# A change to a kernel

A Trainium2 kernel in raw Bass. Each change is traced through the code before it is run; then its result is given, and at the end why.

## The inputs

From the reference program:

~~~python
D_MODEL = 1024
BATCH = 1
SEQ = 256
DEPTH = 2
CHUNK = 64
Q_BLOCK = 128
HEAD_DIM = 64
N_HEADS_FOX = 6
N_HEADS_SB = 5
N_HEADS_DSA = 5
W_FOX = N_HEADS_FOX * HEAD_DIM
W_SB = N_HEADS_SB * HEAD_DIM
W_DSA = N_HEADS_DSA * HEAD_DIM
KV_LATENT = 128
N_IDX_HEADS = 4
IDX_DIM = 64
TOPK_MAX = 256
ROPE_THETA = 500000.0
ROPE_DIM = HEAD_DIM // 4
D_FF = 2816
N_BRANCH = 3
EPS = 1e-6
D_IN = 3 * W_FOX + N_HEADS_FOX + 3 * W_SB + W_DSA + KV_LATENT + N_IDX_HEADS * IDX_DIM + IDX_DIM + N_IDX_HEADS + N_BRANCH * D_MODEL
SWA_Q_HEADS = 8
SWA_KV_HEADS = 2
SWA_WINDOW = 128
MOBA_HEADS = 8
MOBA_BLOCK = 256
MOBA_TOPK = 3
MOBA_Q_CHUNK = 32
D_FF_2 = 4 * D_MODEL
ROPE_THETA_2 = 10000.0
NORM_EPS = 1e-6
NEG_INF = -1e30
SWA_Q_W = SWA_Q_HEADS * HEAD_DIM
SWA_KV_W = SWA_KV_HEADS * HEAD_DIM
MOBA_W = MOBA_HEADS * HEAD_DIM
IN_SPLITS = [SWA_Q_W, SWA_KV_W, SWA_KV_W, MOBA_W, MOBA_W, MOBA_W, D_MODEL, D_MODEL]
IN_W = int(sum(IN_SPLITS))
_drawn_inputs = setup_inputs
def setup_inputs(seed=0):
    out = dict(first_inputs(seed))
    for name, value in second_inputs(seed + 1).items():
        if name != "x":
            out[name + "_2"] = value
    return out
def setup_inputs(seed=0):
    import zlib
    import numpy as np
    out = dict(_drawn_inputs(seed))
    spreads = {}
    factors = {'g_kv_latent': 7.096,
     'g_idx_k': 3.031,
     'g_ffn2': 4.048,
     'g_final': 2.805,
     'rms_mix_2': 8.0,
     'q_norm_swa_2': 8.0,
     'k_norm_swa_2': 8.0,
     'q_norm_moba_2': 8.0,
     'k_norm_moba_2': 8.0,
     'swa_sinks_2': 8.0}
    for name, (base, spread) in spreads.items():
        noise = np.random.default_rng([zlib.crc32(name.encode()), seed]).standard_normal(out[name].shape)
        drawn = base * np.exp(spread * noise) if base else spread * noise
        out[name] = __import__('jax').numpy.asarray(drawn.astype(out[name].dtype))
    for name, factor in factors.items():
        out[name] = (out[name] * factor).astype(out[name].dtype)
    return out
~~~

## The kernel

This version passes the check below. Parts that the changes do not touch are left out, as marked.

~~~python
from contextlib import ExitStack
import numpy as np
import concourse.bass as bass
from concourse import mybir
ALU = mybir.AluOpType
ACT = mybir.ActivationFunctionType
AX = mybir.AxisListType
F32 = mybir.dt.float32
F32R = mybir.dt.float32r
I32 = mybir.dt.int32
P = 128
SEQ, D, LAYERS = 256, 1024, 2
NT = SEQ // P
KD = D // P
HD = 64
EPS = 1e-6
SCALE = HD ** -0.5
# ... lines 18 to 22 left out
FF1 = 2816 // P
FOX, SB, DSA, IDX = 6, 5, 5, 4
ROPE1 = 8
BRANCH1, BRANCH2 = 3, 2
YT1 = 9
# ... lines 28 to 31 left out
YT2 = 8
# ... lines 33 to 36 left out
OUT = [(16, 8), (16, 8), (16, 0)]
# ... lines 38 to 40 left out
SLOTS1 = [(16, 8)] * FF1 + PROJ1 + GATE1 + UP1 + OUT + [(16, 8)] * FF1
SLOTS2 = PROJ2 + GATE2 + UP2 + OUT + [(8, 8)] * FF2
assert len(SLOTS1) % 2 == 0 and len(SLOTS2) % 2 == 0
UP_BANKS = (4, 6, 0, 2)
# ... lines 45 to 55 stand in the diff
P2_G, P2_BADA, P2_QK, P2_SINK, P2_END = 0, 16, 64, 320, 328
# ... lines 57 to 64 left out
class LayerSems:
    def __init__(self, sem, parity):
        def one(name):
            return sem(f"{name}_{parity}")
# ... lines 69 to 82 left out
        self.turned = one("turned")
# ... lines 84 to 86 left out
        self.scores_ready = one("scores_ready")
# ... lines 88 to 100 stand in the diff
        self.forget_rows_ready = one("forget_rows_ready")
# ... lines 102 to 104 left out
        self.gate_copied = one("gate_copied")
        self.gates_ready = one("gates_ready")
        self.up_taken = one("up_taken")
        self.merged_sum = one("merged_sum")
# ... lines 109 to 115 stand in the diff
        self.ada_hi_ready = one("ada_hi_ready")
# ... lines 117 to 124 left out
class Walk:
    def __init__(self, slots, n0, count, group, groups_before):
        self.tiles = [(n, kind, i, i == slots[n][kind] - 1)
                      for n in range(n0, n0 + count) for kind in (0, 1) for i in range(slots[n][kind])]
        self.group = group
        self.mark = []
        g = groups_before
        for e in range(group - 1, len(self.tiles), group):
            n, kind, _, end = self.tiles[e]
            if end:
                self.mark.append(("ab"[kind], parts_before(slots, kind, n + 1)))
            else:
                g += 1
                self.mark.append(("g", g))
        self.groups_after = g
class Count:
    def __init__(self, eng, sem):
        self.eng, self.sem, self.n, self.loop = eng, sem, 0, None
# ... lines 143 to 150 left out
    def also(self, ins):
        ins.then_inc(self.sem, 1)
        self.n += 1
def feed_forward_steps(eng, tiles, step, chain=None):
# ... lines 155 to 157 left out
    before = chain.n if chain else 0
# ... lines 159 to 166 left out
        chain.loop = None
        chain.n = before + per * turns
# ... lines 169 to 171 left out
def schedule1():
    items = [("ckv", 0), ("kv", 0), ("sb", 0), ("sb", 1), ("turn", 0), ("turn", 1), ("sb", 2), ("sb", 3)]
    items += [("idx", h) for h in range(IDX)]
    items += [("turn", 2), ("turn", 3)]
    items += [("fox", h) for h in range(FOX)]
    items += [("sb", 4)] + [("dsa", h) for h in range(DSA)]
    return items
def schedule2():
    items = [("turn", 0), ("turn", 1), ("swa", 0), ("swa", 1), ("turn", 2)]
    items += [("swa", h) for h in range(2, SWA)] + [("turn", h) for h in range(3, 7)]
    items += [("moba", h) for h in range(MOBA)]
    return items
# ... lines 184 to 189 left out
    parts = []
    for g, at in enumerate(GATE_TICKS[blk]):
# ... lines 192 to 199 left out
HEADS = ("fox", "sb", "dsa", "swa", "moba")
# ... lines 201 to 203 left out
# ... lines 204 to 209 stand in the diff
def count_upto(items, tick, what):
    return sum(1 for x in items[:tick + 1] if x and what(x[0]))
def build(nc, a):
    with ExitStack() as ctx:
        start = 16512
        at = [start]
        def put(name, shape, dt=F32, where=None):
            size = int(np.prod(shape[1:])) * 4
            off = at[0] if where is None else where
            t = nc.alloc_sbuf_tensor_at(name, shape, dt, offset=off)
            if where is None:
                at[0] = off + (size + 31) // 32 * 32
            return t
# ... lines 223 to 227 left out
        hhi, hlo = hboth[:, :, 0, :], hboth[:, :, 1, :]
# ... lines 229 to 234 left out
        rstd = put("rstd", [P, 64])
# ... lines 236 to 247 left out
        mid = at[0] = (at[0] + 127) // 128 * 128
        apart = (mid + 74752 + 511) // 512 * 512
# ... lines 250 to 259 left out
        up_low = put("up_low_products", [P, 2, 2, SEQ], F32, mid + 17408 + (KD + 3 * ADA_CHUNKS) * ADA * 4)
# ... lines 261 to 270 stand in the diff
        kvv = put("latent_k_v", [P, NT, P])
        fsp = put("forget_softplus", [P, 3, NT, FOX])
# ... lines 273 to 276 left out
        iscore = put("index_scores", [P, 384])
        selmask = put("selection_mask", [P, 384])
        top8 = put("top_eight", [P, 8])
# ... lines 280 to 308 stand in the diff
            return consts[:, c:c + 384]
        ps = ctx.enter_context(nc.psum_tensor("psum", [P, 8, 512], F32))
        def sem(name):
            return ctx.enter_context(nc.semaphore(name))
        land = [[sem(f"landed_{k}{u}") for u in range(2)] for k in "ab"]
        lo_ready = [sem("low_a_ready"), sem("low_b_ready")]
        layer_open = sem("layer_open")
        params_in, ada_in = [sem("params_in_0"), sem("params_in_1")], [sem("ada_in_0"), sem("ada_in_1")]
        small_in, x_in = sem("small_in"), [sem("x_in_0"), sem("x_in_1")]
        rope_in, ident_in, consts_in = sem("rope_in"), sem("identity_in"), sem("constants_in")
# ... lines 319 to 325 stand in the diff
# ... lines 326 to 328 left out
        def now():
            return sets[layer_at[0] % 2]
# ... lines 331 to 339 left out
        SL = {1: SLOTS1, 2: SLOTS2}
# ... lines 341 to 347 left out
        def _(sp):
# ... lines 349 to 354 left out
            def first_load():
                half = TA * P // 2
                src = a["w1_ffn_a_a"]
                sp.dma_start(raw[0][:, 0, 0:half], src[0, 0, :, 0:half]).then_inc(first_in, 16)
                sp.dma_start(raw[0][:, 0, half:2 * half], src[0, 0, :, half:2 * half]).then_inc(land[0][0], 16)
# ... lines 360 to 366 stand in the diff
                for l in range(LAYERS):
# ... lines 368 to 411 left out
        def _(pool):
# ... lines 413 to 449 left out
            for k in range(2 * LAYERS):
# ... lines 451 to 460 left out
# ... lines 461 to 466 stand in the diff
                eng.wait_ge(layer_open, layer_at[0])
        def turn_list(blk, order):
            return [[(i, source(blk, i), 64 if (blk, i) == (1, 6) else P) for i in pair] for pair in order]
# ... lines 470 to 480 stand in the diff
# ... lines 481 to 483 left out
        TURNED = {1: lambda i: (tt1[:, i, :], SCALE if i >= 4 else 1.0),
# ... lines 485 to 491 left out
        def _(pe):
            state = {}
            def mm3(out, l_hi, l_lo, r_hi, r_lo, start, stop):
                pe.matmul(out, l_hi, r_hi, start=start, stop=False, skip_group_check=True)
                pe.matmul(out, l_hi, r_lo, start=False, stop=False, skip_group_check=True)
                return pe.matmul(out, l_lo, r_hi, start=False, stop=stop, skip_group_check=True)
# ... lines 498 to 519 left out
            def hold(bank, count):
                for _ in range(count):
                    pe.matmul(ps[:, bank, 3 * P:4 * P], ident, ident, start=True, stop=True, skip_group_check=True)
# ... lines 523 to 723 left out
            def item_scores(blk, items, tick):
# ... lines 725 to 742 left out
                bank = SCORE_BANKS[tick % 2]
# ... lines 744 to 750 stand in the diff
                    m = pe.matmul(ps[:, bank, SEQ + P:2 * SEQ], f[1], consts[:, C_U:C_U + P], start=False, stop=True,
                                  skip_group_check=True)
# ... lines 753 to 762 left out
            def item_turn(blk, items, tick):
# ... lines 764 to 770 stand in the diff
                for b in range(3):
# ... lines 772 to 801 stand in the diff
                    pe.wait_ge(now().gain_copied, 2)
                for tick in range(len(items) + TURN_LAG + 1):
                    for g, part in gate_parts(blk, tick):
                        gate_tile(l, blk, walk, g, part)
                    if tick < len(items) and items[tick]:
# ... lines 807 to 842 stand in the diff
# ... lines 843 to 874 left out
            for blk in (1, 2):
                for l in range(LAYERS):
                    enter_layer(LAYERS * (blk - 1) + l)
                    state.clear()
                    if blk == 1:
# ... lines 880 to 883 left out
                        project_rows(l, 1, FF1, 2, 0)
# ... lines 885 to 892 stand in the diff
                    else:
# ... lines 894 to 897 left out
# ... lines 898 to 905 stand in the diff
        def _(act):
# ... lines 907 to 909 left out
            def seen(s, name, k=1):
                state[name] = state.get(name, 0) + k
                act.wait_ge(s, state[name])
# ... lines 913 to 1066 left out
            def project_rows(l, blk, n0, pairs, pairs_before, during={}):
                for pair in range(pairs_before, pairs_before + pairs):
# ... lines 1069 to 1071 left out
                    for kind in (0, 1):
                        w = (512, 256)[kind]
                        for t in range(NT):
                            g = 4 * pair + 2 * kind + t
                            if t == NT - 1:
                                mark = ("ab"[kind], parts_before(SL[blk], kind, n + 2))
# ... lines 1078 to 1084 stand in the diff
                                out = tok2[:, t, c:c + w]
# ... lines 1086 to 1141 left out
            def item_copy(blk, items, tick):
                if tick < 0 or tick >= len(items) or not items[tick] or items[tick][0] not in HEADS:
# ... lines 1144 to 1151 stand in the diff
                late = QK_LATE if blk == 1 else 0
# ... lines 1153 to 1156 left out
                act.activation(out, ps[:, g % 2, 0:SEQ], ACT.Copy, scale=scale).then_inc(now().gate_copied, 1)
            def gate_tanh(blk, f):
                n = BRANCH1 if blk == 1 else BRANCH2
                g = (g1 if blk == 1 else g2)[:, f * n:(f + 1) * n, :].rearrange("p a b -> p (a b)")
# ... lines 1161 to 1168 stand in the diff
                    for g in gates_of(blk, tick):
# ... lines 1170 to 1178 left out
            def token_exp_log():
                act.wait_ge(now().tok_ask, 1)
                chain(act.activation(fsp[:, 1, :, :], fsp[:, 1, :, :], ACT.Exp, scale=-1.0))
                act.activation(fsp[:, 1, :, :], fsp[:, 1, :, :], ACT.Ln, bias=1.0).then_inc(now().tok_answer, 1)
            def token_rsqrt(width):
                seen(now().ms_ready, "ms")
# ... lines 1185 to 1196 stand in the diff
                split_high(l, blk, 0, n0 + 1)
                gate_tanh(blk, 1)
                split_high(l, blk, 1, n0 + 1)
                for f in (2, 3):
# ... lines 1201 to 1207 stand in the diff
                merged(1)
                split_high(l, blk, 1, n0 + 2)
                gate_tanh(blk, 5)
                merged(2)
                for f in (6, 7):
                    gate_tanh(blk, f)
                merged(3)
                split_high(l, blk, 0, n0 + 3)
                merged(4)
                split_high(l, blk, 1, n0 + 3)
                merged(5)
                merged(6)
                if blk == 1:
                    split_high(l, blk, 0, n0 + 4)
                merged(7)
                if blk == 2:
                    split_high(l, blk, 0, n0 + 4)
                act.preload_act_table_set("natural_log_exp_and_others")
                for n in range(n0 + 3, n0 + 6):
                    split_high(l, blk, 1, n + 1)
                    if n < n0 + 5:
                        split_high(l, blk, 0, n + 2)
# ... lines 1230 to 1236 left out
            for blk in (1, 2):
                for l in range(LAYERS):
# ... lines 1239 to 1244 left out
                    if blk == 1:
# ... lines 1246 to 1249 left out
                        project_rows(l, 1, FF1, 2, 0)
# ... lines 1251 to 1257 stand in the diff
                    else:
# ... lines 1259 to 1266 left out
# ... lines 1267 to 1273 stand in the diff
                        feed_forward(l, 2, 18, FF2, 1, {1: lambda: gain_row(2, 0), 2: lambda: gain_row(3, 1)})
        @block.vector
        def _(dve):
# ... lines 1277 to 1279 left out
            def seen(s, name, k=1):
                state[name] = state.get(name, 0) + k
                dve.wait_ge(s, state[name])
# ... lines 1283 to 1393 left out
            def feed_forward(l, blk, n0, tiles, gates, extra={}):
# ... lines 1395 to 1398 left out
                def step(j, p, turn):
# ... lines 1400 to 1480 left out
# ... lines 1481 to 1487 stand in the diff
                    if n0 and turn is None and j == (tiles - 2 if gates == 2 else tiles - 1):
# ... lines 1489 to 1518 left out
            def gain_diagonals(g0, h):
# ... lines 1520 to 1522 left out
                dve.tensor_tensor(diag[:, :, :], ident.unsqueeze(1).broadcast_to([P, 4, P]),
                                  cols.unsqueeze(2).broadcast_to([P, 4, P]), ALU.mult).then_inc(now().diag_ready, 1)
            def row_splits(l, blk, n0, pair):
# ... lines 1526 to 1528 left out
# ... lines 1529 to 1536 stand in the diff
# ... lines 1537 to 1551 left out
            def item_early(blk, items, tick):
# ... lines 1553 to 1580 left out
                elif kind == "ckv":
                    dve.wait_ge(now().prep_copied, 1)
                    for r in (slice(32, 64), slice(96, P)):
                        dve.tensor_tensor(frow[r, :], ps[r, bank, SEQ:2 * SEQ], frow[r, :].bitcast(F32),
                                          ALU.subtract).then_inc(now().forget_rows_ready, 1)
                elif kind == "idx":
# ... lines 1587 to 1593 stand in the diff
# ... lines 1594 to 1596 left out
            def item_late(items, tick):
# ... lines 1598 to 1601 left out
                dve.wait_ge(now().log_ready, count_upto(items, tick, lambda k: k == "sb"))
# ... lines 1603 to 1605 left out
# ... lines 1606 to 1637 stand in the diff
# ... lines 1638 to 1649 left out
            def rotate1(v, heads):
                h = v.rearrange("p t (h d) -> p t h d", d=HD)
                r = consts[:, C_ROPE:C_ROPE + 32].rearrange("p (t c d) -> p t c d", t=NT, c=2)
                shape = [P, NT, heads, ROPE1]
                cos = r[:, :, 0, :].unsqueeze(2).broadcast_to(shape)
                sin = r[:, :, 1, :].unsqueeze(2).broadcast_to(shape)
                rotate(h[:, :, :, 0:ROPE1], h[:, :, :, ROPE1:2 * ROPE1], cos, sin,
                       [rope_tmp[:, i, :, 0:heads, :] for i in range(4)])
# ... lines 1658 to 1664 stand in the diff
                    chain(dve.tensor_reduce(ms[:, 2 + t:3 + t], iscore[:, P:P + HD], AX.X, ALU.add))
# ... lines 1666 to 1678 stand in the diff
                chain(dve.tensor_tensor(fsp[:, 1, :, :], fsp[:, 1, :, :], fsp[:, 2, :, :], ALU.subtract))
# ... lines 1680 to 1682 left out
                dve.tensor_copy(fcol[:, :, :, 0:FOX],
# ... lines 1684 to 1699 stand in the diff
                rotate1(kvv[:, :, 0:HD], 1)
                chain.also(dve.tensor_copy(dup1[:, :, 1, 0:HD], kvv[:, :, 0:HD]))
                dve.tensor_copy(dup1[:, :, 1, HD:2 * HD], kvv[:, :, 0:HD]).then_inc(now().tokens_ready, 1)
# ... lines 1703 to 1754 left out
            TOKEN_WORK = {
                1: {3: tokens1_latent,
                    12: lambda: top_rounds(0, 2), 13: lambda: top_rounds(0, 2), 14: lambda: top_rounds(0, 2),
                    15: lambda: top_rounds(0, 2), 16: lambda: top_rounds(1, 2), 17: lambda: top_rounds(1, 2),
# ... lines 1759 to 1774 stand in the diff
                def merged_low(f):
                    dve.wait_ge(now().merged_high, f + 1)
                    dve.tensor_tensor(hlo[:, f, :], msum[:, f % 2, :], hhi[:, f, :].bitcast(F32),
                                      ALU.subtract).then_inc(now().merged_ready, 1)
# ... lines 1779 to 1861 left out
            for blk in (1, 2):
                for l in range(LAYERS):
# ... lines 1864 to 1878 left out
                    if blk == 1:
# ... lines 1880 to 1882 left out
                        norm(lambda k: g(8 + k), after=lambda: (keep_ada(l, 0, now()), split_low(l, 1, 1, FF1),
                                                                       split_low(l, 1, 0, FF1 + 1)))
# ... lines 1885 to 1891 stand in the diff
                        pending_ada = (l, 1, now())
                    else:
# ... lines 1894 to 1896 left out
# ... lines 1897 to 1903 stand in the diff
# ... lines 1904 to 1909 left out
    def pad(w, rows=None, cols=None):
# ... lines 1911 to 1931 left out
    w, at, cut = inputs["w_in"], 0, {}
    for key, n in (("qa", 384), ("ka", 384), ("va", 384), ("fa", FOX), ("qb", 320), ("kb", 320), ("vb", 320),
                   ("qc", 320), ("ckv", 128), ("qi", 256), ("ki", 64), ("wi", IDX), ("gates", 3 * D)):
# ... lines 1935 to 2021 left out
~~~

## The check

Each version is built for the chip and then run in the instruction-level simulator with its race detector on. The run must end, and the outputs must be finite and agree with the reference within bounds. A version can fail by a data race, a semaphore race, a deadlock, NaN or inf, wrong values, a read of memory that it has not written, or a refusal by the build. The simulator fills memory that was never written with NaN and refuses most reads of bytes that still belong to an earlier tile. The race detector takes semaphore waits and drains, with what follows from them, as order. Queue order serves between TensorE's matmuls and transposes, except in the row-tile case below; on another engine it does not order a compute instruction's write after an earlier compute instruction's read, whatever the distance. It also counts as data races, when nothing orders them, two engines on one PSUM bank and 32-partition quadrant, reads included; two matmuls from different row tiles of one tiling mode into one bank and quadrant; and two Pool instructions in which different Q7 cores both read or both write the same 16 partitions, the cores being counted from each operand's start partition. A wait on an engine's compute instruction covers its earlier compute instructions. Most reads of SBUF or PSUM bytes last written under another tensor's name are refused, padding included.

## Change 1, to the kernel above

~~~diff
--- before.py
+++ after.py
@@ -45,11 +45,9 @@
 SLOTS, TURN_LAG = 4, 3
 QK_EARLY, QK_LATE = 6, 6
 FILL1, FILL_SLOTS1 = FF1 + 6, 10
-Y_EARLY = 4
-Y_HEADS = {1: (10, 10, 11, 15, 16), 2: (4, 8, 12, 16)}
+PT_SLOTS = 3
 NORM_BANK = 4
 ADA_BANK = 2
-HOLD_VALUES = {1: {}, 2: {}}
 ROW_BANKS = 6
 SCORE_BANKS = (2, 3)
 P1_G, P1_GKV, P1_BF, P1_GIDX, P1_WKV, P1_END = 0, 24, 25, 31, 95, 223
@@ -88,13 +86,13 @@
         self.scores_taken = one("scores_taken")
         self.max_ready = one("max_ready")
         self.probs_ready = one("probs_ready")
+        self.probs_scaled = one("probs_scaled")
         self.abs_ready = one("abs_ready")
         self.log_ready = one("log_ready")
         self.stick_ready = one("stick_ready")
         self.pt_ready = one("pt_ready")
         self.pt_copied = one("pt_copied")
         self.pv_ready = one("pv_ready")
-        self.y_done = one("y_done")
         self.prep_ready = one("prep_ready")
         self.prep_copied = one("prep_copied")
         self.tokens_ready = one("tokens_ready")
@@ -109,7 +107,6 @@
         self.merged_high = one("merged_high")
         self.merged_ready = one("merged_ready")
         self.sums_ready = one("sums_ready")
-        self.y_turned = one("y_turned")
         self.yhi_ready = one("yhi_ready")
         self.ylo_ready = one("ylo_ready")
         self.ada_used = one("ada_used")
@@ -204,6 +201,16 @@
 def paired(items, tick):
     kind, h = items[tick]
     return kind in HEADS + ("idx",) and h % 2 == 0 and tick + 1 < len(items) and items[tick + 1] == (kind, h + 1)
+SOFTMAX = ("fox", "dsa", "swa", "moba")
+Y_FIRST = {"fox": 0, "sb": 3, "dsa": 6, "swa": 0, "moba": 4}
+def y_groups(items):
+    out = []
+    for tick, item in enumerate(items):
+        if item[0] in HEADS and item[1] % 2 == 0:
+            out.append((Y_FIRST[item[0]] + item[1] // 2, (tick, tick + 1) if paired(items, tick) else (tick,)))
+    return out
+def group_ending(items, tick):
+    return next(((n, tile, ticks_) for n, (tile, ticks_) in enumerate(y_groups(items)) if ticks_[-1] == tick), None)
 def heads_before(items, tick):
     back = [i for i in range(tick % SLOTS, tick, SLOTS) if items[i] and items[i][0] in HEADS]
     return count_upto(items, back[-1], lambda k: k in HEADS) if back else 0
@@ -261,10 +268,12 @@
         up_sum = put("up_sums", [P, 2, 2, SEQ], F32, mid + 21504 + (KD + 3 * ADA_CHUNKS) * ADA * 4)
         ada_lo = put("ada_sums_low", [P, ADA_CHUNKS * ADA], F32R, mid + 17408 + (KD + 2 * ADA_CHUNKS) * ADA * 4)
         at[0] = mid
-        tok1 = put("tokens_one", [P, NT, 4, 384])
+        tok1 = put("tokens_one", [P, 2, NT, 2, 384])
         qk1 = put("q_k_turned_one", [P, 4, 3, SEQ])
         g1 = put("gates_one", [P, 24, SEQ])
-        y1 = put("y_one", [P, NT, YT1 * P])
+        y_at1 = [mid + NT * 768 * 4 + 2048 * i for i in range(FOX // 2)]
+        y_at1 += [at[0] + 2048 * i for i in range(YT1 - FOX // 2)]
+        at[0] += 2048 * (YT1 - FOX // 2)
         tt1 = put("turned_one", [P, 7, SEQ])
         dup1 = put("index_and_latent_keys", [P, NT, 2, P])
         kvt = put("latent_turned", [P, SEQ])
@@ -280,29 +289,33 @@
         sm = put("scores", [P, SLOTS, 384])
         aux = put("softplus", [P, 2, 384])
         run = put("stick_sums", [P, 384])
-        pts = put("probs_turned", [P, 2, 384])
+        pts = put("probs_turned", [P, PT_SLOTS, 384])
         rope_tmp = put("rope_temp", [P, 4, NT, 5, ROPE1])
         end1 = at[0]
         at[0] = mid
         tok2 = put("tokens_two", [P, NT, W_IN2])
         tt2 = put("turned_two", [P, 14, SEQ])
         g2 = put("gates_two", [P, 16, SEQ])
-        y2 = put("y_two", [P, NT, YT2 * P])
+        y_at2 = [at[0] + 2048 * i for i in range(YT2)]
+        at[0] += 2048 * YT2
         dup2 = put("window_keys_doubled", [P, NT, 2, P])
         sm2 = put("scores_two", [P, SLOTS, 384])
-        pts2 = put("probs_turned_two", [P, 2, 384])
+        pts2 = put("probs_turned_two", [P, PT_SLOTS, 384])
         rope_tmp2 = put("rope_temp_two", [P, 4, 16 * ROPE2])
         sq2 = put("squares_two", [P, 1024])
         diag = put("gain_diagonals", [P, 4, P])
         end2 = at[0]
         gtb = put("residual_gain", [P, D], F32, end2)
-        gfin = put("final_gain", [P, D], F32, max(end1, end2 + 4096))
+        gfin = put("final_gain", [P, D], F32, end2 - 6144)
         assert mid + 25600 + (KD + 3 * ADA_CHUNKS) * ADA * 4 <= max(end1, end2)
-        assert max(end1, end2 + 4096) + 4096 <= nc.sbuf_usable_end, (end1, end2)
-        yhi = put("y_high", [P, YT1, SEQ], F32R, mid)
-        ylo = put("y_low", [P, YT1, SEQ], F32R, mid + YT1 * SEQ * 4)
-        mt = put("merge_terms", [P, 3, SEQ], F32, max(end1, end2) - 5 * SEQ * 4)
-        msum = put("merge_sums", [P, 2, SEQ], F32, max(end1, end2) - 2 * SEQ * 4)
+        assert max(end1, end2 + 4096) <= nc.sbuf_usable_end, (end1, end2)
+        assert apart + 4096 + 128 <= end2 - 6144
+        y_high = {b: [put(f"y_high_{b}{i}", [P, SEQ], F32R, o) for i, o in enumerate(ys)]
+                  for b, ys in ((1, y_at1), (2, y_at2))}
+        y_low = {b: [put(f"y_low_{b}{i}", [P, SEQ], F32R, o + 1024) for i, o in enumerate(ys)]
+                 for b, ys in ((1, y_at1), (2, y_at2))}
+        mt_of = {b: put(f"merge_terms_{b}", [P, 3, SEQ], F32, e - 5 * SEQ * 4) for b, e in ((1, end1), (2, end2))}
+        msum_of = {b: put(f"merge_sums_{b}", [P, 2, SEQ], F32, e - 2 * SEQ * 4) for b, e in ((1, end1), (2, end2))}
         ident = consts[:, C_ID:C_ID + P]
         ones = consts[:, C_U + P:C_U + 2 * P]
         def mask(c):
@@ -319,7 +332,7 @@
         first_in, first_high, first_low = sem("first_half_in"), sem("first_half_high"), sem("first_half_low")
         ada_copied, ada_stored, mod_in = sem("ada_rows_copied"), sem("ada_rows_stored"), sem("modulation_in")
         ada_rows_out = nc.dram_tensor("modulation_scratch", (2 * LAYERS, ADA_ROWS * SEQ), F32).ap()
-        final_gain_in, out_done = sem("final_gain_in"), sem("out_done")
+        final_gain_in, final_row_in, out_done = sem("final_gain_in"), sem("final_row_in"), sem("out_done")
         angles_ready, tables_ready = sem("angles_ready"), sem("tables_ready")
         setup_chain, setup_vector = sem("setup_chain"), sem("setup_vector")
         sets = [LayerSems(sem, parity) for parity in range(2)]
@@ -360,7 +373,6 @@
                 sp.dma_start(raw[1][:, 0, :], a["w1_ffn_a_b"][0, 0]).then_inc(land[1][0], 16)
             def late_constants():
                 sp.dma_start(consts[:, P:C_ROPE], a["consts"][:, P:C_ROPE]).then_inc(consts_in, 16)
-                sp.dma_start(gfin[:, :], a["g_final"]).then_inc(final_gain_in, 16)
                 sp.dma_start(small[:, 40:40 + KD], a["g_final_columns"]).then_inc(final_gain_in, 16)
             for blk in (1, 2):
                 slots = SL[blk]
@@ -461,6 +473,8 @@
                 if blk == 1:
                     pool.wait_ge(now().scale_ready, 2 * (2 * NT) + 1)
                     ada_loads(l, 1)
+                    if k == LAYERS - 1:
+                        pool.dma_start(gfin[:, :], a["g_final"]).then_inc(final_row_in, 16)
                     turn_modulation(2 * l)
         def await_next_layer(eng, n0):
             if n0 and 0 < layer_at[0] < 2 * LAYERS - 1:
@@ -470,11 +484,11 @@
         def source(blk, i):
             if blk == 1:
                 if i < 2:
-                    return lambda t: tok1[:, t, 3, P + i * P:P + (i + 1) * P]
+                    return lambda t: tok1[:, 1, t, 1, P + i * P:P + (i + 1) * P]
                 if i < 4:
                     return lambda t: dup1[:, t, i - 2, :]
                 c = (i - 4) * P
-                return lambda t: tok1[:, t, 2, c:min(c + P, DSA * HD)]
+                return lambda t: tok1[:, 1, t, 0, c:min(c + P, DSA * HD)]
             if 4 <= i < 6:
                 return lambda t: dup2[:, t, i - 4, :]
             c = i * P if i < 4 else 768 + (i - 6) * P
@@ -744,7 +758,7 @@
                 m = None
                 if kind == "ckv":
                     for t in range(NT):
-                        pe.transpose(ps[:, bank, t * P:(t + 1) * P], tok1[:, t, 3, 0:P], ident)
+                        pe.transpose(ps[:, bank, t * P:(t + 1) * P], tok1[:, 1, t, 1, 0:P], ident)
                     f = [fcol[:, t, :, :].rearrange("p a b -> p (a b)") for t in range(NT)]
                     pe.matmul(ps[:, bank, SEQ:2 * SEQ], f[0], consts[:, C_U:C_U + SEQ], start=True, stop=False,
                               skip_group_check=True)
@@ -764,7 +778,10 @@
                 if tick < 0 or tick >= len(items) or not items[tick] or items[tick][0] not in HEADS:
                     return
                 e = count_upto(items, tick, lambda k: k in HEADS)
-                pe.wait_ge(now().probs_ready, e)
+                if items[tick][0] in SOFTMAX:
+                    pe.wait_ge(now().probs_scaled, count_upto(items, tick, lambda k: k in SOFTMAX))
+                else:
+                    pe.wait_ge(now().probs_ready, e)
                 if e > 2:
                     pe.wait_ge(now().pt_copied, e - 2)
                 s = (sm if blk == 1 else sm2)
@@ -772,30 +789,34 @@
                     m = pe.transpose(ps[:, 4 + e % 2, b * P:(b + 1) * P], s[:, tick % SLOTS, b * P:(b + 1) * P], ident)
                 m.then_inc(now().pt_ready, 1)
             def item_values(blk, items, tick):
-                if tick < 0 or tick >= len(items) or not items[tick] or items[tick][0] not in HEADS:
+                group = group_ending(items, tick)
+                if group is None:
                     return
-                kind, h = items[tick]
-                e = count_upto(items, tick, lambda k: k in HEADS)
-                if e > 2:
-                    pe.wait_ge(now().y_done, e - 2)
-                hold(6 + e % 2, HOLD_VALUES[blk].get(e, 0))
-                pe.wait_ge(now().pt_copied, e)
-                q = (pts if blk == 1 else pts2)[:, e % 2, :]
-                bank = 6 + e % 2
-                def v(t):
+                n, _, ticks_ = group
+                bank = 6 + n % 2
+                if n >= 2:
+                    pe.wait_ge(now().ylo_ready, n - 1)
+                pe.wait_ge(now().pt_copied, count_upto(items, tick, lambda k: k in HEADS))
+                def turned(at):
+                    return (pts if blk == 1 else pts2)[:, count_upto(items, at, lambda k: k in HEADS) % PT_SLOTS, :]
+                def v(at, t):
+                    kind, h = items[at]
                     if kind == "fox":
-                        return tok1[:, t, 0, h * HD:(h + 1) * HD]
+                        return tok1[:, 0, t, 0, h * HD:(h + 1) * HD]
                     if kind == "sb":
-                        return tok1[:, t, 1, h * HD:(h + 1) * HD]
+                        return tok1[:, 0, t, 1, h * HD:(h + 1) * HD]
                     if kind == "dsa":
                         return kvv[:, t, HD:2 * HD]
                     if kind == "swa":
                         return tok2[:, t, 640 + (h // 4) * HD:640 + (h // 4 + 1) * HD]
                     return tok2[:, t, 1792 + h * HD:1792 + (h + 1) * HD]
-                pe.matmul(ps[:, bank, 0:HD], q[:, 0:P], v(0), start=True, stop=True, skip_group_check=True)
-                pe.matmul(ps[:, bank, HD:2 * HD], q[:, P:2 * P], v(0), start=True, stop=False, skip_group_check=True)
-                pe.matmul(ps[:, bank, HD:2 * HD], q[:, 2 * P:3 * P], v(1), start=False, stop=True,
-                          skip_group_check=True).then_inc(now().pv_ready, 1)
+                for i, at in enumerate(ticks_):
+                    pe.matmul(ps[i * HD:(i + 1) * HD, bank, 0:SEQ], v(at, 0), turned(at)[:, 0:SEQ], start=True, stop=False,
+                              skip_group_check=True)
+                for i, at in enumerate(ticks_):
+                    m = pe.matmul(ps[i * HD:(i + 1) * HD, bank, P:SEQ], v(at, 1), turned(at)[:, SEQ:3 * P], start=False,
+                                  stop=True, skip_group_check=True)
+                m.then_inc(now().pv_ready, 1)
             def ticks(l, blk, items, gates, walk):
                 pe.wait_ge(now().proj_copied, 8 + QK_EARLY if blk == 1 else 12)
                 if blk == 2:
@@ -807,36 +828,25 @@
                         item_scores(blk, items, tick)
                     item_turn(blk, items, tick - TURN_LAG)
                     item_values(blk, items, tick - TURN_LAG - 1)
-                    if tick == len(items) + TURN_LAG - 1:
-                        turn_y(blk, 0, Y_EARLY)
-            def turn_y(blk, first, end):
-                if first == 0:
-                    pe.wait_ge(now().gate_copied, QK_LATE + 24 if blk == 1 else 16)
-                y = y1 if blk == 1 else y2
-                for i in range(first, end):
-                    b = (i // 2) % 4
-                    pe.wait_ge(now().y_done, Y_HEADS[blk][i // 2])
-                    if i % 2 == 0 and i // 2 >= 4:
-                        pe.wait_ge(now().ylo_ready, i // 2 - 3)
-                    for t in range(NT):
-                        m = pe.transpose(ps[:, b, (i % 2) * SEQ + t * P:(i % 2) * SEQ + (t + 1) * P],
-                                         y[:, t, i * P:(i + 1) * P], ident)
-                    if i % 2 == 1 or i == end - 1:
-                        m.then_inc(now().y_turned, 1)
-            def up_and_out(l, blk, up_walk, tiles, branches, out_n0):
+            def up_and_out(l, blk, items, up_walk, tiles, branches, out_n0):
+                parts = [tile for tile, _ in y_groups(items)]
+                parts_waited = 0
                 for f in range(KD):
+                    if f == 2:
+                        pe.wait_ge(now().gate_copied, QK_LATE + 24 if blk == 1 else 16)
                     if f >= 4:
                         pe.wait_ge(now().up_taken, f - 3)
                     per = tiles // branches
                     for i in range(tiles):
                         tile = up_walk.tiles[f * tiles + i]
                         enter(l, blk, tile)
-                        if f == 0 and i % 2 == 0:
-                            pe.wait_ge(now().ylo_ready, i // 2 + 1)
+                        if f == 0 and parts.index(i) + 1 > parts_waited:
+                            parts_waited = parts.index(i) + 1
+                            pe.wait_ge(now().ylo_ready, parts_waited)
                         hi, lo = weight(tile)
                         br = i // per
                         bank = UP_BANKS[f % 4] + br // 2
-                        m = mm3(ps[:, bank, (br % 2) * SEQ:(br % 2 + 1) * SEQ], hi, lo, yhi[:, i, :], ylo[:, i, :],
+                        m = mm3(ps[:, bank, (br % 2) * SEQ:(br % 2 + 1) * SEQ], hi, lo, y_high[blk][i][:, :], y_low[blk][i][:, :],
                                 i % per == 0, i % per == per - 1)
                         finish(m, i == tiles - 1, tile)
                 pe.wait_ge(now().up_taken, KD - 2)
@@ -885,8 +895,7 @@
                         project_turned(l, 1, Walk(SLOTS1, FF1 + 4, 2, KD, 4), QK_EARLY, 8)
                         pe.wait_ge(params_in[layer_at[0] % 2], 16 * (layer_at[0] // 2 + 1))
                         ticks(l, 1, schedule1(), QK_LATE + 24, Walk(SLOTS1, FILL1, FILL_SLOTS1, KD, 0))
-                        turn_y(1, Y_EARLY, YT1)
-                        up_and_out(l, 1, Walk(SLOTS1, FF1 + 16, 3, YT1, 0), YT1, 3, FF1 + 19)
+                        up_and_out(l, 1, schedule1(), Walk(SLOTS1, FF1 + 16, 3, YT1, 0), YT1, 3, FF1 + 19)
                         norm(before=4)
                         feed_forward(l, 1, FF1 + 22, FF1, 2)
                         ada = ada_rows(l, FF1 + 22)
@@ -898,8 +907,7 @@
                         project_rows(l, 2, 4, 1, 2)
                         spread_gain(7, 2)
                         ticks(l, 2, schedule2(), 16, Walk(SLOTS2, 6, 6, KD, 0))
-                        turn_y(2, Y_EARLY, YT2)
-                        up_and_out(l, 2, Walk(SLOTS2, 12, 3, YT2, 0), YT2, 2, 15)
+                        up_and_out(l, 2, schedule2(), Walk(SLOTS2, 12, 3, YT2, 0), YT2, 2, 15)
                         norm(before=8, behind=1)
                         feed_forward(l, 2, 18, FF2, 1, {1: lambda: spread_gain(2, 3), 2: lambda: spread_gain(3, 4)})
         @block.scalar
@@ -1078,7 +1086,7 @@
                             else:
                                 mark = ("g", 2 * pair + kind + 1)
                             if blk == 1:
-                                out = tok1[:, t, 2 - 2 * pair:4 - 2 * pair, :].rearrange("p a b -> p (a b)")
+                                out = tok1[:, 1 - pair, t, :, :].rearrange("p a b -> p (a b)")
                                 out = out[:, kind * 512:kind * 512 + w]
                             else:
                                 c = pair * 768 + kind * 512
@@ -1144,8 +1152,17 @@
                     return
                 e = count_upto(items, tick, lambda k: k in HEADS)
                 act.wait_ge(now().pt_ready, e)
-                act.activation((pts if blk == 1 else pts2)[:, e % 2, :], ps[:, 4 + e % 2, 0:384],
+                act.activation((pts if blk == 1 else pts2)[:, e % PT_SLOTS, :], ps[:, 4 + e % 2, 0:384],
                                ACT.Copy).then_inc(now().pt_copied, 1)
+            def y_high_part(blk, items, tick):
+                group = group_ending(items, tick)
+                if group is None:
+                    return
+                n, tile, ticks_ = group
+                act.wait_ge(now().pv_ready, n + 1)
+                rows = slice(0, HD * len(ticks_))
+                act.activation(y_high[blk][tile][rows, :], ps[rows, 6 + n % 2, 0:SEQ], ACT.Copy,
+                               scale=0.5).then_inc(now().yhi_ready, 1)
             def gate_tile(blk, walk, g):
                 mark = walk.mark[g]
                 act.wait_ge({"a": now().used[0], "b": now().used[1], "g": now().group_done}[mark[0]], mark[1])
@@ -1161,8 +1178,9 @@
                 act.wait_ge(now().gate_copied, (f + 1) * n + (QK_LATE if blk == 1 else 0))
                 act.activation(g, g, ACT.Tanh, scale=0.5).then_inc(now().gates_ready, 1)
             def ticks(l, blk, items, gates, walk, n0):
-                for tick in range(len(items) + TURN_LAG + 1):
+                for tick in range(len(items) + TURN_LAG + 2):
                     item_copy(blk, items, tick - TURN_LAG - 1)
+                    y_high_part(blk, items, tick - TURN_LAG - 2)
                     stick_exp(items, tick - 1)
                     if tick in TOKEN_WORK_ACT[blk]:
                         TOKEN_WORK_ACT[blk][tick]()
@@ -1185,12 +1203,6 @@
                 rsqrt(width, 1.0)
             TOKEN_WORK_ACT = {1: {},
                               2: {0: lambda: token_rsqrt(32)}}
-            def turn_y(blk, tiles):
-                for i in range(0, tiles, 2):
-                    w = min(2, tiles - i)
-                    seen(now().y_turned, "y_turned")
-                    act.activation(yhi[:, i:i + w, :].rearrange("p a b -> p (a b)"), ps[:, (i // 2) % 4, 0:w * SEQ],
-                                   ACT.Copy, scale=0.5).then_inc(now().yhi_ready, 1)
             def up_and_out(l, blk, n0):
                 act.preload_act_table_set("exp_and_others")
                 gate_tanh(blk, 0)
@@ -1201,7 +1213,7 @@
                     gate_tanh(blk, f)
                 def merged(f):
                     act.wait_ge(now().merged_sum, f + 1)
-                    act.activation(hhi[:, f, :], msum[:, f % 2, :], ACT.Copy).then_inc(now().merged_high, 1)
+                    act.activation(hhi[:, f, :], msum_of[blk][:, f % 2, :], ACT.Copy).then_inc(now().merged_high, 1)
                 merged(0)
                 split_high(l, blk, 0, n0 + 2)
                 gate_tanh(blk, 4)
@@ -1251,7 +1263,6 @@
                         done_groups = project_turned(l, 1, FF1 + 4, 4)
                         w = Walk(SLOTS1, FILL1, FILL_SLOTS1, KD, done_groups)
                         ticks(l, 1, schedule1(), QK_LATE + 24, w, FILL1)
-                        turn_y(1, YT1)
                         up_and_out(l, 1, FF1 + 16)
                         norm(lambda k: pr()[:, P1_G + 16 + k:P1_G + 17 + k], after=lambda: split_high(l, 1, 0, FF1 + 23))
                         feed_forward(l, 1, FF1 + 22, FF1, 2)
@@ -1267,7 +1278,6 @@
                         gain_row(7, 1)
                         w = Walk(SLOTS2, 6, 6, KD, 6)
                         ticks(l, 2, schedule2(), 16, w, 6)
-                        turn_y(2, YT2)
                         up_and_out(l, 2, 12)
                         norm(lambda k: ncol[:, KD + k:KD + k + 1], lambda k: mod[:, 24 + k:25 + k],
                              after=lambda: split_high(l, 2, 0, 19))
@@ -1481,7 +1491,8 @@
                     if n0 and turn is None and j == tiles - 3:
                         await_next_layer(dve, n0)
                         if layer_at[0] == LAYERS - 1:
-                            dve.wait_ge(final_gain_in, 32)
+                            dve.wait_ge(final_gain_in, 16)
+                            dve.wait_ge(final_row_in, 16)
                             chain.also(dve.tensor_tensor(gtb[:, :], gfin[:, :], gfin[:, :], ALU.mult))
                         if layer_at[0] >= LAYERS - 1:
                             next_layer(modulation_columns)
@@ -1529,8 +1540,9 @@
                 split_low(l, blk, 0, n + 3)
                 split_low(l, blk, 1, n + 2)
             def projections1(l):
-                chain.also(dve.memset(y1[:, :, 384 + SB * HD:768], 0.0))
-                chain.also(dve.memset(y1[:, :, 768 + DSA * HD:YT1 * P], 0.0))
+                for tile in (5, 8):
+                    for part in (y_high, y_low):
+                        chain.also(dve.memset(part[1][tile][HD:2 * HD, :].bitcast(F32), 0.0))
                 row_splits(l, 1, FF1, 0)
                 row_splits(l, 1, FF1, 1)
                 split_low(l, 1, 1, FF1 + 5)
@@ -1587,7 +1599,7 @@
                     dve.wait_ge(now().prep_copied, count_upto(items, tick, lambda k: k in PREP))
                     for t, c in ((0, slice(0, P)), (1, slice(P, 3 * P))):
                         base = consts[:, C_CHUNK + c.start:C_CHUNK + c.stop] if h == 0 else iscore[:, c]
-                        m = dve.scalar_tensor_tensor(iscore[:, c], s[:, c], tok1[:, t, 1, 320 + h:321 + h], base,
+                        m = dve.scalar_tensor_tensor(iscore[:, c], s[:, c], tok1[:, 0, t, 1, 320 + h:321 + h], base,
                                                      ALU.mult, ALU.add)
                         if t == 0:
                             chain.also(m)
@@ -1606,32 +1618,34 @@
                 chain(dve.tensor_tensor_scan(run[:, P:3 * P][:, ::-1], u[:, P:3 * P][:, ::-1], u[:, P:3 * P][:, ::-1],
                                              0.0, ALU.add, ALU.bypass))
                 dve.tensor_tensor(s, s, run[:, :], ALU.subtract).then_inc(now().stick_ready, 1)
-            def item_y(blk, items, tick):
-                if tick < 0 or tick >= len(items) or not items[tick] or items[tick][0] not in HEADS:
+            def scale_probs(blk, items, tick):
+                if tick < 0 or tick >= len(items) or not items[tick] or items[tick][0] not in SOFTMAX:
                     return
-                kind, h = items[tick]
-                e = count_upto(items, tick, lambda k: k in HEADS)
-                dve.wait_ge(now().pv_ready, e)
-                y = y1 if blk == 1 else y2
-                c = {"fox": 0, "sb": 384, "dsa": 768, "swa": 0, "moba": 512}[kind] + h * HD
-                src = ps[:, 6 + e % 2, 0:P].rearrange("p (t d) -> p t d", t=NT)
-                out = y[:, :, c:c + HD]
-                if kind == "sb":
-                    dve.tensor_copy(out, src).then_inc(now().y_done, 1)
-                    return
+                dve.wait_ge(now().probs_ready, count_upto(items, tick, lambda k: k in HEADS))
+                s = (sm if blk == 1 else sm2)[:, tick % SLOTS, :]
                 r = rowsum[:, tick, :]
-                if kind == "swa":
+                if items[tick][0] == "swa":
                     chain(dve.tensor_tensor(r, r, sinkexp[:, tick, :], ALU.add))
                 chain(dve.reciprocal(r, r))
-                dve.tensor_tensor(out, src, r.unsqueeze(2).broadcast_to([P, NT, HD]), ALU.mult).then_inc(now().y_done, 1)
+                chain.also(dve.tensor_scalar(s[:, 0:P], s[:, 0:P], r[:, 0:1], None, ALU.mult))
+                dve.tensor_scalar(s[:, P:3 * P], s[:, P:3 * P], r[:, 1:2], None, ALU.mult).then_inc(now().probs_scaled, 1)
+            def y_low_part(blk, items, tick):
+                group = group_ending(items, tick)
+                if group is None:
+                    return
+                n, tile, ticks_ = group
+                rows = slice(0, HD * len(ticks_))
+                dve.wait_ge(now().yhi_ready, n + 1)
+                dve.scalar_tensor_tensor(y_low[blk][tile][rows, :], ps[rows, 6 + n % 2, 0:SEQ], 0.5,
+                                         y_high[blk][tile][rows, :].bitcast(F32), ALU.mult,
+                                         ALU.subtract).then_inc(now().ylo_ready, 1)
             def ticks(l, blk, items, gates, n0):
                 for tick in range(len(items) + TURN_LAG + 2):
+                    scale_probs(blk, items, tick - 2)
                     item_late(items, tick - 1)
                     if tick < len(items) and items[tick]:
                         item_early(blk, items, tick)
-                    if tick == len(items) + TURN_LAG + 1:
-                        turn_y(0, Y_EARLY)
-                    item_y(blk, items, tick - TURN_LAG - 2)
+                    y_low_part(blk, items, tick - TURN_LAG - 2)
                     for g in gates_of(blk, tick):
                         if g % 3 == 0:
                             split_low(l, blk, 1, n0 + g // 3 + 1)
@@ -1658,7 +1672,7 @@
             def tokens1():
                 dve.wait_ge(now().proj_copied, 8)
                 for t in range(NT):
-                    lat, key = tok1[:, t, 3, 0:P], tok1[:, t, 2, DSA * HD:DSA * HD + HD]
+                    lat, key = tok1[:, 1, t, 1, 0:P], tok1[:, 1, t, 0, DSA * HD:DSA * HD + HD]
                     chain(dve.tensor_tensor(iscore[:, 0:P], lat, lat, ALU.mult))
                     chain(dve.tensor_reduce(ms[:, t:t + 1], iscore[:, 0:P], AX.X, ALU.add))
                     chain(dve.tensor_tensor(iscore[:, P:P + HD], key, key, ALU.mult))
@@ -1666,13 +1680,13 @@
                 chain(dve.tensor_scalar(ms[:, 0:2], ms[:, 0:2], 1.0 / P, None, ALU.mult))
                 dve.tensor_scalar(ms[:, 2:4], ms[:, 2:4], 1.0 / HD, None, ALU.mult).then_inc(now().ms_ready, 1)
                 bias = pr()[:, P1_BF:P1_BF + FOX].unsqueeze(1).broadcast_to([P, NT, FOX])
-                chain(dve.tensor_tensor(fsp[:, 0, :, :], tok1[:, :, 1, 324:324 + FOX], bias, ALU.add))
+                chain(dve.tensor_tensor(fsp[:, 0, :, :], tok1[:, 0, :, 1, 324:324 + FOX], bias, ALU.add))
                 dve.scalar_tensor_tensor(fsp[:, 1, :, :], fsp[:, 0, :, :], -1.0, fsp[:, 0, :, :], ALU.mult,
                                          ALU.max).then_inc(now().tok_ask, 1)
             def tokens1_forget():
                 newton(4, 1.0)
-                chain.also(dve.tensor_scalar(tok1[:, 0, 3, 0:P], tok1[:, 0, 3, 0:P], rstd[:, 0:1], None, ALU.mult))
-                dve.tensor_scalar(tok1[:, 1, 3, 0:P], tok1[:, 1, 3, 0:P], rstd[:, 1:2], None,
+                chain.also(dve.tensor_scalar(tok1[:, 1, 0, 1, 0:P], tok1[:, 1, 0, 1, 0:P], rstd[:, 0:1], None, ALU.mult))
+                dve.tensor_scalar(tok1[:, 1, 1, 1, 0:P], tok1[:, 1, 1, 1, 0:P], rstd[:, 1:2], None,
                                   ALU.mult).then_inc(now().tokens_ready, 1)
                 dve.wait_ge(now().tok_answer, 1)
                 chain(dve.tensor_scalar(fsp[:, 2, :, :], fsp[:, 0, :, :], 0.0, None, ALU.min))
@@ -1684,16 +1698,16 @@
                                 fsp[:, 1, :, :].unsqueeze(2).broadcast_to([P, NT, 4, FOX])).then_inc(now().tokens_ready, 1)
             def tokens1_index():
                 for t in range(NT):
-                    key = tok1[:, t, 2, DSA * HD:DSA * HD + HD]
+                    key = tok1[:, 1, t, 0, DSA * HD:DSA * HD + HD]
                     chain(dve.scalar_tensor_tensor(key, key, rstd[:, 2 + t:3 + t], pr()[:, P1_GIDX:P1_GIDX + HD],
                                                    ALU.mult, ALU.mult))
-                rotate1(tok1[:, :, 2, DSA * HD:DSA * HD + HD], 1)
+                rotate1(tok1[:, 1, :, 0, DSA * HD:DSA * HD + HD], 1)
                 for c in (0, HD):
-                    chain.also(dve.tensor_copy(dup1[:, :, 0, c:c + HD], tok1[:, :, 2, DSA * HD:DSA * HD + HD]))
-                rotate1(tok1[:, :, 3, P:P + IDX * HD], IDX)
+                    chain.also(dve.tensor_copy(dup1[:, :, 0, c:c + HD], tok1[:, 1, :, 0, DSA * HD:DSA * HD + HD]))
+                rotate1(tok1[:, 1, :, 1, P:P + IDX * HD], IDX)
                 dve.drain().then_inc(now().tokens_ready, 1)
             def tokens1_queries():
-                rotate1(tok1[:, :, 2, 0:DSA * HD], DSA)
+                rotate1(tok1[:, 1, :, 0, 0:DSA * HD], DSA)
                 dve.drain().then_inc(now().tokens_ready, 1)
             def tokens1_latent():
                 dve.wait_ge(now().prep_copied, 2)
@@ -1759,16 +1773,9 @@
                     18: lambda: top_rounds(1, 2), 19: lambda: (top_rounds(1, 2), finish_selection())},
                 2: {1: lambda: tokens2_b(0, False), 3: lambda: tokens2_b(0, True),
                     5: lambda: tokens2_b(1, False), 7: lambda: tokens2_b(1, True)}}
-            def turn_y(first, tiles):
-                for i in range(first, tiles, 2):
-                    w = min(2, tiles - i)
-                    seen(now().yhi_ready, "yhi")
-                    dve.scalar_tensor_tensor(ylo[:, i:i + w, :].rearrange("p a b -> p (a b)"),
-                                             ps[:, (i // 2) % 4, 0:w * SEQ], 0.5,
-                                             yhi[:, i:i + w, :].bitcast(F32).rearrange("p a b -> p (a b)"),
-                                             ALU.mult, ALU.subtract).then_inc(now().ylo_ready, 1)
             def merge(l, blk, walk, n0, branches, gt):
                 g = g1 if blk == 1 else g2
+                mt, msum = mt_of[blk], msum_of[blk]
                 split_low(l, blk, 0, n0 + 1)
                 splits = [(k, n0 + i + d) for i in range(6) for k, d in ((1, 1), (0, 2))][:-2]
                 split_at = {0: 1, 1: 1, 2: 1, 4: 1, 5: 1}
@@ -1885,7 +1892,6 @@
                         dve.wait_ge(consts_in, 16)
                         projections1(l)
                         ticks(l, 1, schedule1(), QK_LATE + 24, FILL1)
-                        turn_y(Y_EARLY, YT1)
                         merge(l, 1, Walk(SLOTS1, FF1 + 16, 3, YT1, G_AT[1]), FF1 + 16, 3, False)
                         norm(lambda k: g(16 + k), after=lambda: (split_low(l, 1, 0, FF1 + 23), split_low(l, 1, 1, FF1 + 22)))
                         feed_forward(l, 1, FF1 + 22, FF1, 2)
@@ -1897,7 +1903,6 @@
                         gain_diagonals(16, 0)
                         projections2(l)
                         ticks(l, 2, schedule2(), 16, 6)
-                        turn_y(Y_EARLY, YT2)
                         merge(l, 2, Walk(SLOTS2, 12, 3, YT2, G_AT[2]), 12, 2, True)
                         norm(after=lambda: (split_low(l, 2, 0, 19), split_low(l, 2, 1, 18)))
                         feed_forward(l, 2, 18, FF2, 1, {0: lambda: gain_diagonals(40, 0),
~~~

### Trace

1. Hunks in the diff's order.
 - Constants: `PT_SLOTS = 3` is added; the y and hold constants go.
 - Semaphores: `probs_scaled` is added; `y_done` and `y_turned` go.
 - `y_groups` and `group_ending` number pairs of heads.
 - `tok1` becomes [P,2,NT,2,384]; y tiles get addresses; `pts` and `pts2` get three slots; `gfin`, `mt` and `msum` move.
 - `final_row_in` is added and the `gfin` load moves from SP to Pool.
 - PE: `item_turn` waits on `probs_scaled`; `item_values` makes turned values in banks 6 and 7; `turn_y` goes; `up_and_out` reads per-tile tensors.
 - ACT: rows go to the new `tok1`; three-slot copy; `y_high_part`; one more tick.
 - DVE: memsets of tiles 5 and 8, `scale_probs`, `y_low_part`, new `tok1` indices, `mt_of` and `msum_of`.

2. `tok1` indices. Projection pair 0 formerly filled groups 2 and 3 and now fills `tok1[:, 1, t]`; pair 1 fills `tok1[:, 0, t]`. Old groups 0, 1, 2, 3 therefore become (0,0), (0,1), (1,0), (1,1). Values use (0,0) and (0,1), index weights 320+h and forget logits 324 use (0,1), queries and the index key use (1,0), latent and index queries use (1,1). Each printed index agrees.

3. Which bytes do y tiles 0..2 take? `mid + NT*768*4` is mid+6144, and three 2048-byte tiles end at mid+12288: exactly `tok1[:, 1]`. In `schedule1` the ticks are ckv 0, kv 1, sb 2-3, turn 4-5, sb 6-7, idx 8-11, turn 12-13, fox 14-19, sb4 20, dsa 21-25. The first fox group ends at tick 15. ACT writes its high part in trip 20, after `pv_ready` 3. That PE increment covers the transposes of trip 13, and these waited for the DVE rotations through `tokens_ready`. The values left to read lie in `tok1[:, 0]` and `kvv`. No old reader remains among printed lines.

4. Group order in block 1 is tiles 3,4,0,1,2,5,6,7,8, ending at ticks 3,7,15,17,19,20,22,24,25. Do tiles 5 and 8 expose unwritten rows 64-127? `projections1` memsets those rows in both `y_high` and `y_low`, under the names later read, at mid+53248 and mid+59392. `qk1` and `g1` end at mid+49152, so neither overlaps them. The other tiles have both head halves.

5. Value arithmetic. `turned[:, 0:SEQ]` holds both query blocks against keys 0; `turned[:, SEQ:3*P]` is query block 1 against keys 1. The second matmul adds to columns P:SEQ, so out is v.T times the transposed probabilities. Does the second head's `start=True` clear the first head's bits? Outputs occupy partitions 0-63 and 64-127. The Trainium skill's PSUM page limits the clearing to the bank and the quadrants written, so partitions 0-63 keep theirs. Both halves have K=128 and differ only in column tile, which may share a bank.

6. Probability slots. Writing e needs every read of e-3 complete. For e first of a pair that directly follows another pair, group (e-2,e-1) is not yet multiplied, but e-3 belongs to the preceding one. Example fox2: tick 16, e=7, slot 1 held e=4 (sb3), whose values ran in PE trip 11; its transpose is in trip 19. For fox3, e=8 reuses e=5 (fox0): values in trip 19, transpose in trip 20. For dsa4, e=16 reuses e=13 (dsa1), values trip 26, transpose trip 28. ACT's wait on `pt_ready` covers those earlier PE reads. Two slots would not hold; three do.

7. Banks 6 and 7. Group n uses `6 + n % 2` and waits `ylo_ready >= n-1`, thus the low part of n-2. DVE waits `yhi_ready` n+1, so ACT and DVE reads are also apart. Groups 0 and 1 need no earlier y; n=8 waits 7, the completion of group 6.

8. `scale_probs`. It waits `probs_ready` through this head, then chains the reciprocal before its use as pointer scalar. It scales [0,P) by `r[:,0:1]` and the rest by `r[:,1:2]`, matching query rows. The last scaling increments `probs_scaled`, which covers the first. PE waits the softmax-only count: fox0 waits 1, dsa4 waits 11. sb waits only `probs_ready`. The slot's next writer stays behind the PE transpose through the old slot protocol, whose lines are left out. `sinkexp` is read earlier, swa0 in trip 4 instead of 7; its producer is left out.

9. Can the loops deadlock? Head tick x: DVE scales in trip x+2, PE transposes in x+3, ACT copies in x+4. The group ending at x is multiplied in PE trip x+4; ACT and DVE take it in x+5. The tightest bank reuse, group 7 ending 24 against group 5 ending 20, makes PE trip 28 wait on DVE trip 25. Last trips: PE range(30) ends at 29, values tick 25; ACT and DVE range(31) end at 30, parts for tick 25. In block 2 all heads pair and n-2 lies at least four ticks back. No cycle appears in printed lines.

10. `up_and_out`. f=0 writes banks 4 and 5, whose last copies were covered by `pt_copied`. Tile i=0 waits `ylo_ready` 3, i=1 waits 4, i=2 waits 5, i=5 waits 6, through i=8 with 9; tiles 3 and 4 need only 1 and 2. Thus f=1 finds banks 6 and 7 free. f=2 in banks 0 and 1 waits 30 gate copies, or 16 in block 2, replacing the removed wait. Score banks were emptied before the probabilities feeding those y parts.

11. `gfin` sits at end2-6144, the last 2048 bytes being `diag`, so it covers `sq2` exactly. Pool loads it when k=1, block 1's last layer, after `scale_ready` 9, the third norm, hence after merging. DVE waits `final_row_in` 16 before `gfin*gfin`. SP now gives `final_gain_in` one increment of 16, and the printed wait is 16. The assertion keeps the `apart` area below it. Any later read of `gfin` is left out. Block 2 writes `sq2` only afterwards.

12. `mt_of[1]` and `msum_of[1]` cover the end of `pts` and `rope_tmp`. DVE writes them after a PE up product, later than every value read. `msum_of[2]` covers `diag`; the last spread before ticks is earlier on PE, and the next printed diagonal is in feed-forward after `merged_high` 8. `mt_of[2]` covers `sq2` bytes, done before merging.

13. Space. Visible growth is 3072+1536 bytes in block 1 and 8192+1536 in block 2, while the private 4096 bytes of `gfin` go. The absolute total cannot be formed from the printed lines; the asserts guard it.

14. The riskiest new access is ACT's fox `y_high` write over `tok1[:, 1]`; `act.wait_ge(now().pv_ready, n + 1)` closes it. No certain fault was found. What remains is unseen: the space total, late readers of `gfin`, and when `sinkexp` is produced. The forecast is a pass.

Verdict before the run: it passes the check (chance of passing: 77 in 100).

### Result

The version passed the check.

## Why change 1 passed

A near version failed with a data race:

~~~text
RaceCondition: Single-core race (core 0)
WRITE(gain_diagonals_118) without proper synchronization with prior op READ(final_gain_120) which is DVE instruction #1695, but this WRITE is only synchronized with DVE instructions through #1693.
[cut]
~~~

From that version to this one:

~~~diff
--- before.py
+++ after.py
@@ -307,14 +307,14 @@
         end2 = at[0]
         gtb = put("residual_gain", [P, D], F32, end2)
-        gfin = put("final_gain", [P, D], F32, end2 - 4096)
+        gfin = put("final_gain", [P, D], F32, end2 - 6144)
         assert mid + 25600 + (KD + 3 * ADA_CHUNKS) * ADA * 4 <= max(end1, end2)
         assert max(end1, end2 + 4096) <= nc.sbuf_usable_end, (end1, end2)
-        assert apart + 4096 + 128 <= end2 - 4096
+        assert apart + 4096 + 128 <= end2 - 6144
         y_high = {b: [put(f"y_high_{b}{i}", [P, SEQ], F32R, o) for i, o in enumerate(ys)]
                   for b, ys in ((1, y_at1), (2, y_at2))}
         y_low = {b: [put(f"y_low_{b}{i}", [P, SEQ], F32R, o + 1024) for i, o in enumerate(ys)]
                  for b, ys in ((1, y_at1), (2, y_at2))}
-        mt = put("merge_terms", [P, 3, SEQ], F32, max(end1, end2) - 5 * SEQ * 4)
-        msum = put("merge_sums", [P, 2, SEQ], F32, max(end1, end2) - 2 * SEQ * 4)
+        mt_of = {b: put(f"merge_terms_{b}", [P, 3, SEQ], F32, e - 5 * SEQ * 4) for b, e in ((1, end1), (2, end2))}
+        msum_of = {b: put(f"merge_sums_{b}", [P, 2, SEQ], F32, e - 2 * SEQ * 4) for b, e in ((1, end1), (2, end2))}
         ident = consts[:, C_ID:C_ID + P]
         ones = consts[:, C_U + P:C_U + 2 * P]
@@ -1214,5 +1214,5 @@
                 def merged(f):
                     act.wait_ge(now().merged_sum, f + 1)
-                    act.activation(hhi[:, f, :], msum[:, f % 2, :], ACT.Copy).then_inc(now().merged_high, 1)
+                    act.activation(hhi[:, f, :], msum_of[blk][:, f % 2, :], ACT.Copy).then_inc(now().merged_high, 1)
                 merged(0)
                 split_high(l, blk, 0, n0 + 2)
@@ -1776,4 +1776,5 @@
             def merge(l, blk, walk, n0, branches, gt):
                 g = g1 if blk == 1 else g2
+                mt, msum = mt_of[blk], msum_of[blk]
                 split_low(l, blk, 0, n0 + 1)
                 splits = [(k, n0 + i + d) for i in range(6) for k, d in ((1, 1), (0, 2))][:-2]
~~~

The easiest place to break was the new home of `gfin`, which had private space before. `diag` is the last tensor before `end2` and takes 4·128·4 = 2048 bytes; `sq2` is the 4096 bytes before it. With `end2 - 4096`, `gfin` covered all of `diag` and the upper half of `sq2`. The message names a write of `gain_diagonals` against DVE's read of `final_gain`, #1695, ordered only through #1693. The reader is the last read of `gfin` in `final_norm`, whose lines are left out, and the writer the next `gain_diagonals` call; no other printed line writes `diag` on DVE. The deciding rule is the check's: on DVE, queue order does not order a write after an earlier read.

`gfin = put("final_gain", [P, D], F32, end2 - 6144)` ends `gfin` at `end2 - 2048`, where `diag` starts, so the pair shares no byte. `gfin` now lies exactly on `sq2`. The wait that orders the later `sq2` writes is left out; the clean run shows them ordered in the simulator. The `mt_of` and `msum_of` lines also differ, but the message names neither, and their separate effect is not run.

On a chip. No chip run of this version is shown, and a pass in the simulator leaves that open.

The trace in hindsight. The forecast was right. Step 11 came nearest: it placed `gfin` on `sq2` exactly, clear of `diag`. It then ended with "Block 2 writes sq2 only afterwards", which is program order and not a wait; the needed wait is left out, and step 14 ranked the fox tiles as riskiest instead.

Step 9 is false: "The tightest bank reuse, group 7 ending 24 against group 5 ending 20" is four ticks apart. Group 8 ending 25 against group 6 ending 22 is three: PE trip 29 waits on DVE trip 27. No cycle follows.

Steps 8, 11, 12 and 13 rest partly on left-out lines: the `sinkexp` producer, the slot protocol, late `gfin` reads, the `scale_ready` numbering and the space total. The pass settles these doubts for the simulator.

To carry over. When a private buffer is moved onto scratch space, compute its byte range against each tensor there, and for each overlap find the wait that orders the next write after the last read, even when both are VectorE instructions.
